# A change to a kernel

A Trainium2 kernel in raw Bass. Each change is traced through the code before it is run; then its result is given, and at the end why.

## The inputs

From the reference program:

~~~python
D_MODEL = 1024
BATCH = 1
SEQ = 256
DEPTH = 1
CHUNK = 64
PLE_DIM = 256
BRANCH_WIDTH = D_MODEL // 2
N_BRANCH = 4
SG_BLOCK = 128
SG_GROUPS = 4
SG_WIDTH = BRANCH_WIDTH
GLA_HEADS = 4
GLA_DK = 64
GLA_DV = BRANCH_WIDTH // GLA_HEADS
GLA_RANK = 16
GLA_TAU = 16.0
ATT_HEADS = 8
ATT_HD = BRANCH_WIDTH // ATT_HEADS
ATT_BAND = 9
MAX_REL = 256
REL_TABLE = CHUNK + MAX_REL
CONV_WIDTH = BRANCH_WIDTH
CONV_K = 31
D_FF = 4 * D_MODEL
EPS = 1e-6
NEG_INF = -1e30
IN_SPLITS = (SG_WIDTH, SG_WIDTH,
             GLA_HEADS * GLA_DK, GLA_HEADS * GLA_DK, GLA_HEADS * GLA_DV, GLA_HEADS * GLA_DV, GLA_RANK,
             ATT_HEADS * ATT_HD, ATT_HEADS * ATT_HD, ATT_HEADS * ATT_HD,
             CONV_WIDTH, CONV_WIDTH)
IN_COLS = 2 * SG_WIDTH + 2 * GLA_HEADS * GLA_DK + 2 * GLA_HEADS * GLA_DV + GLA_RANK + 3 * ATT_HEADS * ATT_HD + 2 * CONV_WIDTH
M_HEADS = 4
M_HEAD_DIM = 128
M_WIDTH = M_HEADS * M_HEAD_DIM
M_CONV = 4
M_CHUNK = 64
A_HEADS = 8
A_HEAD_DIM = 64
N_MOD = 6
def setup_inputs(seed=0):
    out = dict(first_inputs(seed))
    for name, value in second_inputs(seed + 1).items():
        if name != "x":
            out[name + "_2"] = value
    return out
def setup_inputs(seed=0):
    import zlib
    import numpy as np
    out = dict(_drawn_inputs(seed))
    spreads = {}
    factors = {'sg_ln_g': 4.262,
     'sg_ln_b': 8.0,
     'gla_b_a': 4.42,
     'gla_norm_g': 3.788,
     'conv_dw_b': 4.11,
     'conv_ln_g': 3.356,
     'conv_ln_b': 8.0,
     'b_gate': 8.0,
     'norm3_g': 8.0,
     'b_ple_gate': 8.0,
     'ada_b_2': 2.75,
     'norm1_g_2': 8.0,
     'norm2_g_2': 8.0,
     'normf_g_2': 26.611,
     'conv_b_2': 175.21,
     'm_norm_g_2': 31.552}
    for name, (base, spread) in spreads.items():
        noise = np.random.default_rng([zlib.crc32(name.encode()), seed]).standard_normal(out[name].shape)
        drawn = base * np.exp(spread * noise) if base else spread * noise
        out[name] = jnp.asarray(drawn.astype(out[name].dtype))
    for name, factor in factors.items():
        out[name] = (out[name] * factor).astype(out[name].dtype)
    return out
~~~

## The kernel

This version passes the check below. Parts that the changes do not touch are left out, as marked.

~~~python
from contextlib import ExitStack
import numpy as np
import concourse.bass as bass
from concourse import mybir
F32 = mybir.dt.float32
F32R = mybir.dt.float32r
I32 = mybir.dt.int32
ALU = mybir.AluOpType
ACT = mybir.ActivationFunctionType
AXX = mybir.AxisListType.X
D = 1024
T = 256
KD = 8
SLAB = 8
NRAW = 5
NHL = 4
EPS = 1e-6
NEG = -1e30
FF2 = 2816
NF2 = FF2 // 128
TWO_PI = 6.283185307179586
def plan():
# ... lines 23 to 38 left out
        f("w_gate", (0, n), 0, 8, 8)
        f("w_branch", (0, n), 0, 8, 4)
    f("w_out", (0,), 0, 8, 8)
    f("w_ff1", (0,), 0, 32, 8)
    f("w_ff2", (0,), 0, 8, 32)
    f("w_ple", (0,), 0, 8, 2)
    f("w_ple_gate", (0,), 0, 8, 8)
    f("w_in_2", (0,), 0, 4, 8)
    f("w_in_2", (0,), 512, 4, 8)
    f("w_in_2", (0,), 2048, 1, 8)
    t("w_in_2", (0,), 1024, 512, 8)
    f("w_in_2", (0,), 2056, 8, 8)
    t("w_in_2", (0,), 3080, 512, 8)
    f("w_in_2", (0,), 1536, 4, 8)
    f("w_in_2", (0,), 3592, 16, 8)
    f("p_mlstm_2", (0,), 0, 8, 4)
    f("p_moba_2", (0,), 0, 8, 4)
    f("w_out_2", (0,), 0, 8, 8)
    for j in range(0, NF2, 2):
        f("w_gate_2", (0,), 128 * j, 2, 8)
        f("w_up_2", (0,), 128 * j, 2, 8)
    f("w_down_2", (0,), 0, 8, NF2)
    return p
NAMES = (["v", "gv", "gk", "cg", "ca", "ga", "u", "gq", "gr", "aq", "ak", "av",
          "gt0", "br0", "gt1", "br1", "gt2", "br2", "gt3", "br3", "wo", "ff1", "ff2", "ple", "pg",
          "mq0", "mq1", "mif", "mv", "aqk", "av2", "mo", "gab", "pm", "pa", "wo2"]
         + [f"{a}{j}" for j in range(NF2 // 2) for a in ("zg", "zu")] + ["dn"])
WIDE = ("mq0", "zg0", "zu0")
UNNORMED = ("v", "gv", "gk")
AFTER_VECTOR = ("br3", "wo", "ff2", "pa", "wo2", "dn") + tuple(f"zu{j}" for j in range(1, NF2 // 2))
ASIDE = {("gv", 1): 4}
def main_banks():
    out, n = {}, 0
    for name, (kind, w, lead, c0, m, K) in zip(NAMES, plan()):
        for p in range(2 if kind == "T" else -(-m // 2)):
            if (name, p) in ASIDE:
                out[name, p] = ASIDE[name, p]
            else:
                out[name, p] = n % 3
                n += 1
    return out
LIMIT = {("w_in", 2560): 2576, ("w_in_2", 2048): 2056}
def n_units():
    n = 0
    for kind, w, lead, c0, m, k in plan():
        n += m * k if kind == "F" else (m // 128) * k
    return n
def n_slabs():
    return -(-n_units() // SLAB)
def columns():
    off, at = {}, 0
    for name, n in (("n1g", 8), ("n2g", 8), ("n3g", 8), ("fg", 8), ("m1g", 8), ("m2g", 8), ("mfg", 8),
                    ("bgate", 32), ("bple", 8), ("clg", 4), ("clb", 4), ("cb", 4), ("cw", 124), ("glag", 4),
                    ("bmi", 1), ("bmqk", 8), ("baqk", 8), ("bav", 4), ("bmo", 4), ("bgab", 16),
                    ("c2w", 32), ("c2b", 8), ("mng", 4), ("adab", 48), ("c", 8), ("eps", 1), ("eps2", 1), ("freq", 1)):
        off[name] = at
        at += n
    return off, at
MATS = {"U": 0, "I": 128, "TRI": 256, "RT": 384, "IND": 512, "CM": 514}
NMAT = 514 + 384
def events():
    out, u = {}, 0
    for name, (kind, w, lead, c0, m, K) in zip(NAMES, plan()):
        ev = []
        if kind == "F":
            for p in range(-(-m // 2)):
                n = min(2, m - 2 * p)
                for i in range(n * K):
                    u += 1
                    if u % SLAB == 0 and i < n * K - 1:
                        ev.append(("slab", u / SLAB - 1))
                ev += [("pair", p), ("slab", u / SLAB - 1)]
        else:
            for k in range(K):
                u += m // 128
                if k == K - 1:
                    ev += [("pair", 0), ("pair", 1)]
                if u % SLAB == 0:
                    ev.append(("slab", u / SLAB - 1))
        out[name] = ev
    return out
def slab_ends():
    out, u = {}, 0
    for name, (kind, w, lead, c0, m, K) in zip(NAMES, plan()):
        if kind == "F":
            for p in range(-(-m // 2)):
                u += min(2, m - 2 * p) * K
                if u % SLAB == 0:
                    out[name, p] = u // SLAB - 1
        else:
            u += m // 128 * K
            if u % SLAB == 0:
                out[name, 0] = out[name, 1] = u // SLAB - 1
    return out
ADA = [66, 68, 70, 72, 74, 77, 79, 81] + [97 + i * 13 // 10 for i in range(40)]
SUMS = [ADA[8 * b + 7] + 2 for b in range(6)]
STEPS = {
    "r1": ([3], [4], [3, 5]),
    "xa": ([], [5, 6, 7, 8, 9], [5, 6, 7, 8]),
    "sg": ([14, 14], [8, 11, 12, 15, 16, 22, 24, 25, 26], [9, 23, 24]),
    "gla": ([19, 25, 28, 30, 32, 32, 34, 39], [20, 22, 24, 27, 29, 31, 36, 38, 41, 43],
            [20, 21, 22, 25, 33, 34, 37, 39, 42]),
    "att": ([n for h in range(4) for n in (44 + 6 * h, 48 + 6 * h, 50 + 6 * h)],
            [n for h in range(4) for n in (45 + 6 * h, 47 + 6 * h, 51 + 6 * h)],
            [n for h in range(4) for n in (45 + 6 * h, 48 + 6 * h, 50 + 6 * h)]),
    "conv": ([73, 77], [*(n for n in range(18, 72) if n not in (36, 41, 63, 64)), 75, 79, 80, 81, 82, 83],
             [73, 75, 77, 79, 80, 81, 82]),
    "trig": ([], [98, 100, 102, 104, 106, 108], [104, 110]),
    "ada": ([], ADA, [58]),
    "sums": (SUMS, [n + 1 for n in SUMS] + [SUMS[5] + 3], []),
    "r2": ([98], [96, 100, 101], [98]),
    "xb": ([], [173, 173, 174, 174, 174], [173, 173, 174, 174]),
    "emb": ([], [165, 167, 169], [165, 167, 169]),
    "A": ([183], [177, 178, 181, 186], [175, 178, 180, 184]),
    "final": ([], [202, 206, 210, 214], []),
    "ifg": ([180, 186], [181, 185, 187], [182, 183]),
    "rope": ([186, 188, 190, 192], [187, 189, 191, 193], []),
    "mlstm": ([n + i for n in (190, 202) for i in (1, 3, 5, 7, 9)],
              [190, 192, 194, 198, 201, 202, 204, 204, 206, 210, 213, 213, 214],
              [192, 195, 197, 199, 202, 204, 207, 209, 211, 213]),
    "att2": ([n for h in range(4) for n in (194 + 6 * h, 198 + 6 * h, 200 + 6 * h)],
             [n for h in range(4) for n in (195 + 6 * h, 197 + 6 * h, 201 + 6 * h)],
             [n for h in range(4) for n in (195 + 6 * h, 198 + 6 * h, 200 + 6 * h)]),
    "mfin": ([], [175], [175]),
    "mconv": ([], [*range(177, 189)], [180, 183, 186, 189]),
    "r4": ([232.5], [], []),
    "x4": ([], [234, 235, 235, 235, 235], [234, 235, 235, 235]),
    "zfin": ([], [236, 237, 238], [236, 237]),
}
TAPS = [3] * 24 + [2] * 26
class Signal:
    def __init__(self, h):
        self.h, self.n, self.value, self.fixed = h, 0, {}, False
    def up(self, *name, by=1):
        self.n += by
        for each in (name if isinstance(name[0], tuple) else (name,)):
            self.value[each] = self.n
        return self.h, by
    def at(self, *name):
        return self.h, self.value[name] if self.fixed else 0
    def has(self, *name):
        return name in self.value
class Waiting:
    def __init__(self, engine):
        self.engine, self.seen = engine, {}
    def wait_ge(self, h, value):
        if self.seen.get(h.name, 0) < value:
            self.seen[h.name] = value
            self.engine.wait_ge(h, value)
class Silent:
    def __getattr__(self, name):
        return self
    def __call__(self, *args, **kw):
        return self
def build(nc, A, out):
    ctx = ExitStack()
    COFF, NCOL = columns()
    PLAN = dict(zip(NAMES, plan()))
    NS = n_slabs()
    EVENTS, ENDS = events(), slab_ends()
    steps = [{}, {}, {}]
    for name, after in STEPS.items():
        for of, each in zip(steps, after if isinstance(after, tuple) else (after,) * 3):
            for n in each:
                of.setdefault(n, []).append(name)
    pe_steps, v_steps, s_steps = steps
    sp_steps = {}
    for n in ADA:
        sp_steps.setdefault(n, []).append("ada")
    with ctx:
        def sb(name, shape, dt=F32, c=ctx):
            return c.enter_context(nc.sbuf_tensor(name, shape, dt))
        every = []
        def signals(names):
            of = [Signal(ctx.enter_context(nc.semaphore(name))) for name in names.split()]
            every.extend(of)
            return of
        raw = sb("raw", [128, NRAW, SLAB * 128])
        whi = sb("whi", [128, NHL, SLAB * 128], F32R)
        wlo = sb("wlo", [128, NHL, SLAB * 128], F32R)
        cols = sb("cols", [128, NCOL])
        mats = sb("mats", [128, NMAT])
        ones = sb("ones", [128, 128])
        cosT = sb("cosT", [128, T])
        sinT = sb("sinT", [128, T])
        H = sb("H", [128, KD, T])
        Ahi = sb("Ahi", [128, KD, T], F32R)
        Alo = sb("Alo", [128, KD, T], F32R)
        mod = sb("mod", [128, 48])
        modg = sb("modg", [128, 24])
        shb = sb("shb", [128, 8])
        spare = sb("spare", [128, 1])[:, :]
        t512 = [sb(f"t512_{i}", [128, 512]) for i in range(2)]
        nrm = sb("nrm", [128, 5 * T])
        acc, aw, std = nrm[:, 0:T], nrm[:, T:2 * T], nrm[:, 2 * T:3 * T]
        rbc, rbc2 = nrm[:, 3 * T:4 * T], nrm[:, 4 * T:5 * T]
        hv = [t512[i][:, j * T:(j + 1) * T] for i in range(2) for j in range(2)]
        banks = [ctx.enter_context(nc.psum_tensor(f"bank{i}", [128, 512], F32)) for i in range(8)]
        p1 = ExitStack()
        s1 = lambda name, shape, dt=F32: sb(name, shape, dt, p1)
        TB = s1("TB", [128, 8, 384])
        bc1 = s1("bc1", [128, 1792])
        sgw = s1("sgw", [128, 4, 128])
        wa2 = s1("wa2", [16, 256])
        gates = s1("gates", [128, 8, T])
        merged = s1("merged", [128, 8, T])
        u_t = merged[:, 0:4, :]
        vt = merged[:, 4:8, :].rearrange("p (a b) t -> p a (b t)", a=2)
        Yhi = [s1(f"Yhi{i}", [128, 4, T], F32R) for i in range(3)]
        Ylo = [s1(f"Ylo{i}", [128, 4, T], F32R) for i in range(3)]
        St = s1("St", [128, 4, 2, 128])
        Zhi, Zlo = (Yhi[1], Yhi[2]), (Ylo[1], Ylo[2])
        gk = s1("gk", [128, 2, 256])
        gv = s1("gv", [128, 2, 512])
        gq = s1("gq", [128, 2, T])
        gr = s1("gr", [128, 4, T])
        aT = nrm[:, 0:T]
        la = s1("la", [128, 2, 256])
        lb = s1("lb", [128, 2, 256])
        aq = s1("aq", [128, 4, T])
        ak = s1("ak", [128, 4, T])
        av = s1("av", [128, 2, 512])
        ypad = s1("ypad", [128, 4, 30 + T])
        cv = s1("cv", [128, 4, T])
        cg = s1("cg", [128, 4, T])
        dec = s1("dec", [128, 2, 4])
        stat = s1("stat", [128, 16])
        scr = s1("scr", [128, 1024])
        P1 = s1("P1", [128, 2, 384])
        stat2 = s1("stat2", [128, 16])
        p1.close()
        p2 = ExitStack()
        s2 = lambda name, shape, dt=F32: sb(name, shape, dt, p2)
        Fhi = s2("Fhi", [128, 32, T], F32R)
        Flo = s2("Flo", [128, 32, T], F32R)
        Bhi = s2("Bhi", [128, 2, T], F32R)
        araw = s2("araw", [128, 3, 1024])
        aacc0 = s2("aacc0", [128, 1024])
        aacc1 = s2("aacc1", [128, 1024])
        Blo = s2("Blo", [128, 2, T], F32R)
        ple = s2("ple", [128, 8, T])
        ftmp = s2("ftmp", [128, 512])
        p2.close()
        posi, ki = ple[:, 0, :].bitcast(I32), ple[:, 1, :].bitcast(I32)
        ang, kf, pT = ple[:, 2, :], ple[:, 3, :], ple[:, 4:6, :]
        g2, csil = modg[:, 16:24], shb
        aacc = (aacc0, aacc1)
        aw2 = nrm[:, 0:2 * T]
        xb_ = Fhi[:, :, :].rearrange("p a t -> p (a t)")[:, 0:16 * (T + 2)].rearrange("p (h k t) -> p h k t", h=2, k=8)
        hib, lob = xb_[:, 0], xb_[:, 1]
        p3 = ExitStack()
        s3 = lambda name, shape, dt=F32: sb(name, shape, dt, p3)
        Mhi, Mlo = s3("Mhi", [128, 8, T], F32R), s3("Mlo", [128, 8, T], F32R)
        s3("gap", [128, 32])
        bc2 = s3("bc2", [128, 512])
        mpad = s3("mpad", [128, 8, 3 + T])
        mqk = s3("mqk", [128, 8, T])
        mv = s3("mv", [128, 2, 512])
        mo = s3("mo", [128, 4, T])
        ifg = s3("ifg", [128, T])
        ift = s3("ift", [128, 2, 8])
        lf = s3("lf", [128, 2, 4])
        bcum = s3("bcum", [128, 2, 4])
        rcol = s3("rcol", [128, 2, 4])
        a8 = s3("a8", [128, 8, T])
        a8r = s3("a8r", [128, 2, T])
        av2 = s3("av2", [128, 2, 512])
        diag = s3("diag", [128, 2, 2, 128])
        Wt = s3("Wt", [128, 2, 384])
        Wp = s3("Wp", [128, 2, 384])
        mst = s3("mst", [128, 2, 16])
        P3 = s3("P3", [128, 2, 2, 384])
        stat3 = s3("stat3", [128, 16])
        Yahi, Yalo = s3("Yahi", [128, 4, T], F32R), s3("Yalo", [128, 4, T], F32R)
        Ymhi, Ymlo = s3("Ymhi", [128, 4, T], F32R), s3("Ymlo", [128, 4, T], F32R)
        hsc = s3("hsc", [128, 2, 2, T])
        mg2 = a8
        p3g = ExitStack()
        gab = sb("gab", [128, 16, T], F32, p3g)
        p3g.close()
        hi0, lo0 = s3("hi0", [128, 8, T + 2], F32R), s3("lo0", [128, 8, T + 2], F32R)
        p3.close()
        p4 = ExitStack()
        Uhi = sb("Uhi", [128, NF2, T], F32R, p4)
        Ulo = sb("Ulo", [128, NF2, T], F32R, p4)
        sg_ = sb("sg_", [128, 2, 512], F32, p4)
        p4.close()
        def col(name, i=0, p=slice(0, 128)):
            return cols[p, COFF[name] + i:COFF[name] + i + 1]
        def mat(name, n=128):
            return mats[:, MATS[name]:MATS[name] + n]
        ident = mat("I")
        pairv = lambda b: b[:, :].rearrange("p (j t) -> p j t", j=2)
        flat = lambda t, p: t[:, 2 * p:2 * p + 2, :].rearrange("p a t -> p (a t)")
        half = lambda j: slice(j * T, (j + 1) * T)
        TT = ((0, 0, 128), (1, 128, 384))
        pbuf = [(P1[:, 0, :], nrm[:, T:T + 384]), (P1[:, 1, :], nrm[:, T + 384:T + 768])]
        pbuf2 = [(P3[:, 0, 0, :], P3[:, 0, 1, :]), (P3[:, 1, 0, :], P3[:, 1, 1, :])]
        raw_in = signals(" ".join(f"raw{i}" for i in range(NRAW)))
        first_in = signals("first0 first1")
        x_in = signals("x0 x1 x2 x3")
        ar_in = signals("ar0 ar1 ar2")
        g1_in, cols_in, mats_in, bc1_in, sgw_in, wa2_in, tb_in, pos_in, pT_in, bc2_in, stored = signals(
            "g1 cols_l mats_l bc1_l sgw_l wa2_l tb_l pos_l pT_l bc2_l stored")
        hi, lo_v, mm, drained_s, drained_v = signals("hi lo_v mm drained_s drained_v")
        sq, added, summed, root, rstd = signals("sq added summed root rstd")
        ones_v, pad_g, sgm_g, tbm_g, mpad_g = signals("ones_v pad_g sgm_g tbm_g mpad_g")
        xh_s, xh_v = signals("xh_s xh_v")
        xa_m, xa_s, xa_v = signals("xa_m xa_s xa_v")
        xb_m, xb_s, xb_v = signals("xb_m xb_s xb_v")
        x4_m, x4_s, x4_v = signals("x4_m x4_s x4_v")
        ga_s, ga_v = signals("gain_s gain_v")
        ah_s, ah_v = signals("ahead_s ahead_v")
        xf_s, xf_v, xu_m, xu_s, xu_v = signals("xf_s xf_v xu_m xu_s xu_v")
        emb_s, emb_v, emb_m = signals("emb_s emb_v emb_m")
        conv_v, conv_s, conv_pe = signals("conv_v conv_s conv_pe")
        sg_v, sg_s, sg_pe = signals("sg_v sg_s sg_pe")
        gla_v, gla_s, gla_pe = signals("gla_v gla_s gla_pe")
        att_v, att_s, att_pe = signals("att_v att_s att_pe")
        att2_v, att2_s, att2_pe = signals("att2_v att2_s att2_pe")
        gate_s, merge_v, merge_s = signals("gate_s merge_v merge_s")
        res_v, trig_v, trig_s = signals("res_v trig_v trig_s")
        ada_v, ada_s, ada_pe, red_v, mod_v, mod_s = signals("ada_v ada_s ada_pe red_v mod_v mod_s")
        r2_v, aw_v, aw_pe, aw_s, rb_v = signals("r2_v aw_v aw_pe aw_s rb_v")
        shift_s, shift_v, mqk_v, mqk_s = signals("shift_s shift_v mqk_v mqk_s")
        fin_v, fin_s, ifg_v, ifg_s, ifg_pe = signals("fin_v fin_s ifg_v ifg_s ifg_pe")
        ml_v, ml_s, ml_pe, rope_v, rope_pe = signals("ml_v ml_s ml_pe rope_v rope_pe")
        mo_s, gab_s, merge2_v, merge2_s = signals("mo_s gab_s merge2_v merge2_s")
        zg_v, zg_s, fg_s, out_v = signals("zg_v zg_s fg_s out_v")
        def landed(s):
            return raw_in[s % NRAW].at(s)
        def low(s):
            return lo_v.at(s)
        main = {of: banks[n] for of, n in main_banks().items()}
        def drained(name, p):
            return (drained_s if drained_s.has(name, p) else drained_v).at(name, p)
        def sync_program(sp):
            w = Waiting(sp)
            def load_slab(s):
                if s >= NRAW:
                    w.wait_ge(*hi.at(s - NRAW))
                    w.wait_ge(*low(s - NRAW))
                sp.dma_start(raw[:, s % NRAW, :], A["stream"][s]).then_inc(*raw_in[s % NRAW].up(s, by=16))
            def fetch(n):
                if n < 48:
                    if n >= 3:
                        w.wait_ge(*ada_v.at(n - 3))
                    else:
                        w.wait_ge(*gla_s.at("hi", 3))
                        w.wait_ge(*gla_v.at("lo", 3))
                        w.wait_ge(*gla_pe.at("o", 1))
                    sp.dma_start(araw[:, n % 3, :], A["ada"][n % 8, :, (n // 8) * 1024:(n // 8) * 1024 + 1024]
                                 ).then_inc(*ar_in[n % 3].up(n, by=16))
            def ada():
                fetch(0)
                fetch(1)
                for n in range(48):
                    fetch(n + 2)
                    yield
            tasks = {"ada": ada()}
            def load_x(p):
                sp.dma_start(H[:, 2 * p:2 * p + 2, :], A["xT"][:, 2 * p:2 * p + 2, :]).then_inc(*x_in[p].up("in", by=16))
            load_x(0)
            for q in range(2):
                c = slice(q * 512, q * 512 + 512)
                sp.dma_start(raw[:, 0, c], A["stream"][0][:, c]).then_inc(*first_in[q].up("in", by=16))
                if q == 0:
                    load_x(1)
            load_slab(1)
            load_x(2)
            load_x(3)
            load_slab(2)
            sp.dma_start(cols[:, 8:NCOL], A["cols"][:, 8:NCOL]).then_inc(*cols_in.up("in", by=16))
            load_slab(3)
            load_slab(4)
            sp.dma_start(mats[:, :], A["mats"]).then_inc(*mats_in.up("in", by=16))
            for s in range(5, 7):
                load_slab(s)
            for name in NAMES:
                if name == "gq":
                    sp.dma_start(TB[:, :, :], A["TB"]).then_inc(*tb_in.up("in", by=16))
                if name == "ff1":
                    w.wait_ge(*mm.at("wo", 3))
                    sp.dma_start(posi, A["pos"]).then_inc(*pos_in.up("in", by=16))
                    sp.dma_start(pT, A["pT"]).then_inc(*pT_in.up("in", by=16))
                if name == "mq0":
                    w.wait_ge(*mm.at("pg", 3))
                    w.wait_ge(*aw_v.at(3))
                    sp.dma_start(bc2[:, :], A["bc2"]).then_inc(*bc2_in.up("in", by=16))
                for what, n in EVENTS[name]:
                    if what == "pair":
                        continue
                    for s in ((7, 8) if n == 1 else (n + 7,)):
                        if n >= 1 and n == int(n) and s < NS:
                            load_slab(int(s))
                    for task in sp_steps.get(n, ()):
                        if task in tasks:
                            next(tasks[task], None)
                    if n == 7:
                        sp.dma_start(bc1[:, :], A["bc1"]).then_inc(*bc1_in.up("in", by=16))
                        sp.dma_start(sgw[:, :, :], A["sgw"]).then_inc(*sgw_in.up("in", by=16))
                        sp.dma_start(wa2[:, :], A["wa2"]).then_inc(*wa2_in.up("in", by=16))
            for p in range(4):
                w.wait_ge(*out_v.at(p))
                sp.dma_start(out[:, 2 * p:2 * p + 2, :], H[:, 2 * p:2 * p + 2, :]).then_inc(*stored.up(p, by=16))
            w.wait_ge(*stored.at(3))
        def tensor_program(pe):
            w = Waiting(pe)
            def total(tag, b):
                w.wait_ge(*ones_v.at("set"))
                w.wait_ge(*added.at(tag, 3))
                pe.matmul(banks[b][:, 0:T], ones[:, :], acc, start=True, stop=True).then_inc(*summed.up(tag))
            def r1():
                w.wait_ge(*ones_v.at("set"))
                w.wait_ge(*added.at("r1", 3))
                for tt in range(2):
                    for j in range(2):
                        i = pe.matmul(banks[5][:, tt:tt + 1], t512[0][:, j * T + tt * 128:j * T + tt * 128 + 128],
                                      ones[:, 0:1], start=j == 0, stop=j == 1)
                i.then_inc(*summed.up("r1c"))
                for j in range(2):
                    i = pe.matmul(banks[3][:, 0:T], ones[:, :], t512[0][:, half(j)], start=j == 0, stop=j == 1)
                i.then_inc(*summed.up("r1"))
                yield
            def conv():
                w.wait_ge(*att_v.at("lo", 3))
                for ct in range(4):
                    w.wait_ge(*conv_v.at("tap", 30, ct))
                    i = pe.matmul(banks[3][:, 0:T], ones[:, :], cv[:, ct, :], start=ct == 0, stop=ct == 3)
                i.then_inc(*conv_pe.up("mean"))
                yield
                w.wait_ge(*conv_s.at("sq"))
                for ct in range(4):
                    i = pe.matmul(banks[3][:, 0:T], ones[:, :], ypad[:, ct, 0:T], start=ct == 0, stop=ct == 3)
                i.then_inc(*conv_pe.up("var"))
            def sg():
                for gp in range(2):
                    b = banks[(4, 7)[gp]]
                    w.wait_ge(*sgm_g.at("set"))
                    w.wait_ge(*sg_v.at("done", 1))
                    w.wait_ge(*drained("gv", 1))
                    for j in range(2):
                        g = 2 * gp + j
                        for n in range(2):
                            i = pe.matmul(b[:, j * 256 + n * 128:j * 256 + n * 128 + 128],
                                          vt[:, n, g * 128:(g + 1) * 128], sgw[:, g, :], start=True, stop=True)
                    i.then_inc(*sg_pe.up(gp))
                    yield
            def gla():
                w.wait_ge(*drained_v.at("ga", 0))
                w.wait_ge(*wa2_in.at("in"))
                for tt in range(2):
                    i = pe.matmul(banks[5][:, tt * 256:(tt + 1) * 256], aT[0:16, tt * 128:(tt + 1) * 128], wa2[:, :],
                                  start=True, stop=True)
                i.then_inc(*gla_pe.up("z"))
                yield
                w.wait_ge(*mats_in.at("in"))
                w.wait_ge(*gla_v.at("la"))
                for tt in range(2):
                    i = pe.matmul(banks[5][:, tt * 256:(tt + 1) * 256], mat("U"), la[:, tt, :], start=True, stop=True)
                i.then_inc(*gla_pe.up("U"))
                for pr in range(2):
                    for tt in range(2):
                        i = pe.matmul(banks[6][:, 4 * pr + 2 * tt:4 * pr + 2 * tt + 2],
                                      la[:, tt, pr * 128:(pr + 1) * 128], mat("IND", 2), start=True, stop=True)
                i.then_inc(*gla_pe.up("IND"))
                yield
                w.wait_ge(*drained("gv", 1))
                w.wait_ge(*gla_v.at("kd"))
                w.wait_ge(*gla_s.at("dec"))
                for c in range(4):
                    tt, ps = c // 2, slice(64 * (c % 2), 64 * (c % 2) + 64)
                    b = banks[(5, 6, 7, 5)[c]]
                    if c == 2:
                        w.wait_ge(*sg_v.at("add", 1, 1))
                    if c == 3:
                        w.wait_ge(*gla_v.at("state", 0))
                    for pr in range(2):
                        i = pe.matmul(b[:, pr * 256:(pr + 1) * 256], lb[ps, tt, pr * 128:(pr + 1) * 128],
                                      gv[ps, tt, pr * 256:(pr + 1) * 256], start=True, stop=True)
                    i.then_inc(*gla_pe.up("c", c))
                    if c % 2:
                        yield
                for hf in range(2):
# ... lines 523 to 589 left out
            def r2():
                total("r2", 3)
                yield
            def normed():
                w.wait_ge(*added.at("A", 3))
                for j in range(2):
                    i = pe.matmul(banks[7][:, 0:T], ones[:, :], t512[0][:, half(j)], start=j == 0, stop=j == 1)
                i.then_inc(*summed.up("A"))
                yield
            def ifg_task():
                w.wait_ge(*drained("mif", 0))
                for tt in range(2):
                    i = pe.transpose(banks[3][:, tt * 128:tt * 128 + 128], ifg[:, tt * 128:(tt + 1) * 128], ident)
                i.then_inc(*ifg_pe.up("t"))
                yield
                w.wait_ge(*ifg_v.at("lf"))
                b = banks[3]
                pe.matmul(b[:, 0:4], mat("TRI"), lf[:, 0, :], start=True, stop=True)
                pe.matmul(b[:, 4:8], mat("TRI"), lf[:, 1, :], start=True, stop=False)
                pe.matmul(b[:, 4:8], ones[:, :], lf[:, 0, :], start=False, stop=True).then_inc(*ifg_pe.up("b"))
# ... lines 610 to 652 left out
            def rope():
                for p in range(4):
                    b = banks[5 + p % 2]
                    w.wait_ge(*drained("aqk", p))
                    if p >= 2:
                        w.wait_ge(*rope_v.at("m", p - 2))
                    for j in range(2):
                        i = pe.matmul(b[:, j * T:(j + 1) * T], mat("RT"), a8[:, 2 * p + j, :], start=True, stop=True)
                    i.then_inc(*rope_pe.up(p))
                    yield
# ... lines 663 to 698 left out
            def r4():
                total("r4", 3)
                yield
# ... lines 702 to 780 left out
            def bank(name, p):
                if (name, p) in ASIDE:
                    return banks[ASIDE[name, p]]
                if len(held) >= 3:
                    w.wait_ge(*drained(*held[-3]))
                held.append((name, p))
                return banks[(len(held) - 1) % 3]
            def weights(n=1):
                nonlocal u
                s, o = u // SLAB, u % SLAB
                if o == 0:
                    w.wait_ge(*hi.at(s))
                    w.wait_ge(*low(s))
                u += n
                at = slice(o * 128, (o + n) * 128)
                return whi[:, s % NHL, at], wlo[:, s % NHL, at]
            def tick():
                for task in pe_steps.get(u / SLAB - 1, ()):
                    if task in tasks:
                        next(tasks[task], None)
# ... lines 801 to 882 left out
        def vector_program(v):
            w = Waiting(v)
            lows = set()
            def low_part(s):
                if s >= NS or s in lows:
                    return
                lows.add(s)
                w.wait_ge(*hi.at(s))
                if s >= NHL:
                    w.wait_ge(*mm.at("slab", s - NHL))
                v.tensor_tensor(wlo[:, s % NHL, :], raw[:, s % NRAW, :], whi[:, s % NHL, :].bitcast(F32),
                                ALU.subtract).then_inc(*lo_v.up(s))
            def add_squares(tag, p, t):
                w.wait_ge(*sq.at(tag, p))
                if p:
                    w.wait_ge(*added.at(tag, p - 1))
                    v.tensor_tensor(acc, acc, t[:, 0:T], ALU.add).then_inc(*added.up(tag, p, 0))
                    w.wait_ge(*added.at(tag, p, 0))
                    v.tensor_tensor(acc, acc, t[:, T:2 * T], ALU.add).then_inc(*added.up((tag, p)))
                else:
                    v.tensor_tensor(acc, t[:, 0:T], t[:, T:2 * T], ALU.add).then_inc(*added.up((tag, p)))
            def reciprocal(tag, dst):
                w.wait_ge(*root.at(tag))
                v.reciprocal(dst, std).then_inc(*rstd.up(tag))
# ... lines 907 to 920 left out
                def rest(k):
                    w.wait_ge(*s_.at(k))
                    v.scalar_tensor_tensor(out=Alo[:, k, :], in0=hv[k % 4], scalar=shift(k),
                                           in1=Ahi[:, k, :].bitcast(F32), op0=ALU.add, op1=ALU.subtract
                                           ).then_inc(*v_.up(k))
# ... lines 926 to 935 left out
            def r1():
                w.wait_ge(*root.at("r1c"))
                v.reciprocal(stat[:, 10:12], stat[:, 8:10]).then_inc(*rstd.up("r1c"))
                reciprocal("r1", rbc)
                yield
            def xa():
                w.wait_ge(*rstd.at("r1"))
                yield from split_x(lambda k: col("n1g", k), rbc, xa_m, xa_s, xa_v,
                                   lambda k: Ahi[:, k, :], lambda k: Alo[:, k, :])
# ... lines 945 to 1090 left out
            def weigh(hp, buf, st, v_, s_):
                for hf in range(2):
                    w.wait_ge(*s_.at("x", hp, hf))
                    v.reciprocal(st[:, 8 * hf + 6:8 * hf + 8], st[:, 8 * hf + 4:8 * hf + 6]
                                 ).then_inc(*v_.up("r", hp, hf))
                for hf in range(2):
                    w.wait_ge(*v_.at("r", hp, hf))
                    for j, x, y in TT:
                        i = v.tensor_scalar(buf[hf][0][:, x:y], buf[hf][0][:, x:y],
                                            st[:, 8 * hf + 6 + j:8 * hf + 7 + j], None, ALU.mult)
                    i.then_inc(*v_.up("w", hp, hf))
            def att():
                w.wait_ge(*tbm_g.at("set"))
                for hp in range(4):
                    scores(hp, 4, pbuf, stat2, lambda h: TB[:, h, :], att_v, att_s, att_pe)
                    yield
                    weigh(hp, pbuf, stat2, att_v, att_s)
                    yield
                    w.wait_ge(*att_s.at("hi", hp))
                    v.tensor_tensor(Ylo[1][:, hp, :], banks[3][:, 0:T], Yhi[1][:, hp, :].bitcast(F32), ALU.subtract
                                    ).then_inc(*att_v.up("lo", hp))
                    yield
            def att2():
                for hp in range(4):
                    scores(hp, 5, pbuf2, stat3, lambda h: mat("CM", 384), att2_v, att2_s, att2_pe, 0.125)
                    yield
                    weigh(hp, pbuf2, stat3, att2_v, att2_s)
                    yield
                    w.wait_ge(*att2_s.at("hi", hp))
                    v.tensor_tensor(Yalo[:, hp, :], t512[1 - hp % 2][:, 0:T], Yahi[:, hp, :].bitcast(F32),
                                    ALU.subtract).then_inc(*att2_v.up("lo", hp))
                    yield
# ... lines 1123 to 1190 left out
            def r2():
                fg = cols[:, COFF["fg"]:COFF["fg"] + 8]
                v.tensor_tensor(g2, fg, fg, ALU.mult).then_inc(*mod_v.up("fg2"))
                w.wait_ge(*mod_v.at("fg2"))
                v.tensor_scalar(g2, g2, EPS, None, ALU.add).then_inc(*mod_v.up("g2"))
                yield
                reciprocal("r2", rbc)
                yield
                w.wait_ge(*rstd.at("r2"))
                v.tensor_tensor(rbc2, rbc, rbc, ALU.mult).then_inc(*r2_v.up("sq"))
                yield
            def xb():
                w.wait_ge(*rb_v.at("rb"))
                yield from split_shifted(lambda k: modg[:, k:k + 1], lambda k: mod[:, k:k + 1], rbc2, xb_m, xb_s, xb_v)
            def x4():
                w.wait_ge(*rstd.at("r4"))
                yield from split_shifted(lambda k: modg[:, 8 + k:9 + k], lambda k: mod[:, 24 + k:25 + k], rbc,
                                         x4_m, x4_s, x4_v)
            def normed():
                w.wait_ge(*sq.at("A", 1))
                v.tensor_tensor(t512[0][:, :], t512[0][:, :], t512[1][:, :], ALU.add).then_inc(*added.up("A", 1))
                yield
                for p in (2, 3):
                    w.wait_ge(*added.at("A", p - 1))
                    w.wait_ge(*sq.at("A", p))
                    v.tensor_tensor(t512[0][:, :], t512[0][:, :], t512[1][:, :], ALU.add).then_inc(*added.up("A", p))
                    yield
                reciprocal("A", rbc)
                yield
            def final():
                w.wait_ge(*rstd.at("A"))
                for k in range(8):
                    v.scalar_tensor_tensor(out=H[:, k, :], in0=H[:, k, :], scalar=col("fg", k), in1=rbc,
                                           op0=ALU.mult, op1=ALU.mult).then_inc(*res_v.up("fin", k))
                    if k % 2:
                        yield
            def emb():
                for p in range(4):
                    ahead("pg", p, lambda k: modg[:, k:k + 1], hib, lob)
                    weighted(p)
                    yield
# ... lines 1232 to 1266 left out
            def mlstm():
                sc = float(np.float32(128 ** -0.5))
                HF = range(2)
                def diagonals(hp):
                    for i in HF:
                        h = 2 * hp + i
                        if hp:
                            w.wait_ge(*ml_pe.at("b", hp - 1, i))
                        for tt in range(2):
                            k = v.tensor_scalar(diag[:, i, tt, :], ident, rcol[:, tt, h:h + 1], None, ALU.mult)
                        k.then_inc(*ml_v.up("d", hp, i))
# ... lines 1278 to 1377 left out
            def mfin():
                fin_b(0)
                fin_b(1)
                yield
            def zfin():
                yield from fin_zu()
# ... lines 1384 to 1386 left out
            def scaled_low(k, g, hi_, lo_, tile=None):
                return v.scalar_tensor_tensor(out=lo_[:, k, 0:T], in0=H[:, k if tile is None else tile, :], scalar=g,
                                              in1=hi_[:, k, 0:T].bitcast(F32), op0=ALU.mult, op1=ALU.subtract)
            def gain(tag, p, of):
                w.wait_ge(*(drained_v if tag == "wo" else res_v).at(tag, p))
                for k in (2 * p, 2 * p + 1):
                    w.wait_ge(*ga_s.at(tag, k))
                    scaled_low(k, col(of, k), Ahi, Alo).then_inc(*ga_v.up((tag, k)))
            def ahead(tag, p, g, hi_, lo_):
                w.wait_ge(*(drained_v if tag == "wo2" else res_v).at(tag, p))
                for k in (2 * p, 2 * p + 1):
                    w.wait_ge(*ah_s.at(tag, k))
                    scaled_low(k, g(k), hi_, lo_).then_inc(*ah_v.up((tag, k)))
            def shift(tag, src, hi_, lo_):
                for c in (T, T + 1):
                    w.wait_ge(*shift_s.at(tag, c))
                    v.tensor_tensor(lo_[:, :, c], src, hi_[:, :, c].bitcast(F32), ALU.subtract
                                    ).then_inc(*shift_v.up(tag, c))
            def weighted(p):
                if p:
                    w.wait_ge(*sq.at("aw", p))
                    if p > 1:
                        w.wait_ge(*aw_v.at(p - 1))
                    else:
                        w.wait_ge(*summed.at("r3"))
                    v.tensor_tensor(aw2, araw[:, 0, 512:1024] if p == 1 else aw2, araw[:, p % 2, 512:1024], ALU.add
                                    ).then_inc(*aw_v.up(p))
# ... lines 1414 to 1430 left out
            def fin_b(p):
                w.wait_ge(*mm.at("mq0", p))
                bs = [main["mq0", p], banks[4 + p]]
                for j in range(2):
                    v.tensor_tensor(mpad[:, 2 * p + j, 3:3 + T], bs[j][:, 0:T], rbc2, ALU.mult
                                    ).then_inc(*fin_v.up("m", p, j))
                for j in range(2):
                    i = v.tensor_tensor(shb[:, 2 * p + j:2 * p + j + 1], bs[j][:, T:T + 1], col("bmqk", 2 * p + j),
                                        ALU.add)
                i.then_inc(*drained_v.up(("mq0", p)))
            def fin_zg():
                w.wait_ge(*mm.at("zg0", 0))
                bs = [main["zg0", 0], banks[4]]
                for j in range(2):
                    v.tensor_tensor(sg_[:, 0, half(j)], bs[j][:, 0:T], rbc, ALU.mult)
                for j in range(2):
                    i = v.tensor_copy(shb[:, j:j + 1], bs[j][:, T:T + 1])
                i.then_inc(*drained_v.up(("zg0", 0)))
# ... lines 1449 to 1468 left out
            def low_u(j):
                w.wait_ge(*xu_s.at(j))
                v.tensor_tensor(flat(Ulo, j), sg_[:, j % 2, :], flat(Uhi, j).bitcast(F32), ALU.subtract
                                ).then_inc(*xu_v.up(j))
# ... lines 1473 to 1587 left out
            def first_low(k):
                w.wait_ge(*x_in[k // 2].at("in"))
                w.wait_ge(*xh_s.at(k))
                scaled_low(k % 4, col("n1g", k), Yhi[1 + k // 4], Ylo[1 + k // 4], k).then_inc(*xh_v.up(k))
# ... lines 1592 to 1623 left out
            def high_part(s):
                if s >= NS or s in highs:
                    return
                highs.add(s)
                w.wait_ge(*landed(s))
                if s >= NHL:
                    w.wait_ge(*mm.at("slab", s - NHL))
                a.activation(whi[:, s % NHL, :], raw[:, s % NRAW, :], ACT.Copy).then_inc(*hi.up(s))
            def square(tag, p, t):
                a.activation(t, H[:, 2 * p:2 * p + 2, :], ACT.Square).then_inc(*sq.up((tag, p)))
            def square_root(tag, b):
                w.wait_ge(*cols_in.at("in"))
                w.wait_ge(*summed.at(tag))
                a.activation(std, banks[b][:, 0:T], ACT.Sqrt, scale=1.0 / D, bias=col("eps")).then_inc(*root.up(tag))
            def split_x(m_, s_, hi_):
                for k in range(8):
                    w.wait_ge(*m_.at(k))
                    a.activation(hi_(k), hv[k % 4], ACT.Copy).then_inc(*s_.up(k))
                    if k % 2:
                        yield
            def split_shifted(shift, m_, s_):
                for k in range(8):
                    w.wait_ge(*m_.at(k))
                    a.activation(Ahi[:, k, :], hv[k % 4], ACT.Identity, bias=shift(k)).then_inc(*s_.up(k))
                    if k % 2:
                        yield
# ... lines 1650 to 1662 left out
            def xa():
                yield from split_x(xa_m, xa_s, lambda k: Ahi[:, k, :])
# ... lines 1665 to 1726 left out
            def exps(hp, buf, st, v_, s_):
                for hf in range(2):
                    w.wait_ge(*v_.at("n", hp, hf))
                    for j, x, y in TT:
                        i = a.activation(buf[hf][0][:, x:y], buf[hf][0][:, x:y], ACT.Exp,
                                         bias=st[:, 8 * hf + 2 + j:8 * hf + 3 + j],
                                         accum_out=st[:, 8 * hf + 4 + j:8 * hf + 5 + j])
                    i.then_inc(*s_.up("x", hp, hf))
            def turned(hp, bank0, buf, s_, pe_):
                for hf in range(2):
                    w.wait_ge(*pe_.at("t", hp, hf))
                    if hp:
                        w.wait_ge(*pe_.at("o", hp - 1, hf))
                    a.activation(buf[hf][1], banks[bank0 + hf][:, 0:384], ACT.Copy).then_inc(*s_.up("p", hp, hf))
            def att():
                for hp in range(4):
                    exps(hp, pbuf, stat2, att_v, att_s)
                    yield
                    turned(hp, 6, pbuf, att_s, att_pe)
                    yield
                    w.wait_ge(*att_pe.at("o", hp, 1))
                    a.activation(Yhi[1][:, hp, :], banks[3][:, 0:T], ACT.Copy).then_inc(*att_s.up("hi", hp))
                    yield
# ... lines 1750 to 1763 left out
            def trig():
                for dst, shift, name in ((sinT, 0.0, "sin"), (cosT, float(np.float32(np.pi / 2)), "cos")):
                    w.wait_ge(*trig_v.at("angle", shift))
                    a.activation(dst[:, :], dst[:, :], ACT.Sin).then_inc(*trig_s.up(name))
                    yield
            def ada():
                a.activation(csil[:, :], cols[:, COFF["c"]:COFF["c"] + 8], ACT.Silu).then_inc(*ada_s.up("c"))
                yield
            def r2():
                square_root("r2", 3)
                w.wait_ge(*mod_v.at("g2"))
                a.activation(g2, g2, ACT.Sqrt).then_inc(*mod_s.up("g2"))
                yield
            def xb():
                yield from split_shifted(lambda k: mod[:, k:k + 1], xb_m, xb_s)
            def x4():
                yield from split_shifted(lambda k: mod[:, 24 + k:25 + k], x4_m, x4_s)
            def emb():
                for p in range(4):
                    ahead("pg", p, lambda k: modg[:, k:k + 1], hib)
                    w.wait_ge(*mod_s.at("g2"))
                    if p >= 2:
                        w.wait_ge(*aw_v.at(p - 1))
                    for j in range(2):
                        i = a.activation(araw[:, p % 2, 512 + j * T:512 + (j + 1) * T], H[:, 2 * p + j, :], ACT.Square,
                                         scale=g2[:, 2 * p + j:2 * p + j + 1])
                    i.then_inc(*sq.up("aw", p))
                    yield
            def normed():
                w.wait_ge(*xb_v.at(7))
                square("A", 0, t512[0][:, :])
                square("A", 1, t512[1][:, :])
                yield
                for p in (2, 3):
                    w.wait_ge(*added.at("A", p - 1))
                    square("A", p, t512[1][:, :])
                    yield
                w.wait_ge(*rb_v.at("rb"))
                square_root("A", 7)
                yield
            def mconv():
                for p in range(4):
                    w.wait_ge(*mqk_v.at(p, 3, 1))
                    m = mqk[:, 2 * p:2 * p + 2, :]
                    a.activation(m, m, ACT.Silu).then_inc(*mqk_s.up(p))
                    yield
            def ifg_task():
                w.wait_ge(*ifg_v.at("ift"))
                a.activation(lf[:, :, :], ift[:, :, 4:8], ACT.Abs).then_inc(*ifg_s.up("abs"))
                w.wait_ge(*ifg_s.at("abs"))
                a.activation(lf[:, :, :], lf[:, :, :], ACT.Exp, scale=-1.0).then_inc(*ifg_s.up("exp"))
                yield
                w.wait_ge(*ifg_s.at("exp"))
                a.activation(lf[:, :, :], lf[:, :, :], ACT.Ln, bias=1.0).then_inc(*ifg_s.up("ln"))
                yield
# ... lines 1819 to 1847 left out
            def mfin():
                for p in range(2):
                    w.wait_ge(*drained_v.at("mq0", p))
                    for j in range(2):
                        m = mpad[:, 2 * p + j, 3:3 + T]
                        i = a.activation(m, m, ACT.Identity, bias=shb[:, 2 * p + j:2 * p + j + 1])
                    i.then_inc(*fin_s.up(p))
                yield
            def zfin():
                w.wait_ge(*drained_v.at("zg0", 0))
                for j in range(2):
                    g = sg_[:, 0, half(j)]
                    i = a.activation(g, g, ACT.Silu, bias=shb[:, j:j + 1])
                i.then_inc(*zg_s.up("g0"))
                yield
                w.wait_ge(*zg_v.at(0))
                a.activation(flat(Uhi, 0), sg_[:, 0, :], ACT.Copy).then_inc(*xu_s.up(0))
                yield
# ... lines 1866 to 1868 left out
            def gain(tag, p, of):
                w.wait_ge(*(drained_v if tag == "wo" else res_v).at(tag, p))
                for k in (2 * p, 2 * p + 1):
                    a.activation(Ahi[:, k, :], H[:, k, :], ACT.Copy, scale=col(of, k)).then_inc(*ga_s.up((tag, k)))
            def ahead(tag, p, g, hi_):
                w.wait_ge(*(drained_v if tag == "wo2" else res_v).at(tag, p))
                w.wait_ge(*mod_v.at("gg"))
                for k in (2 * p, 2 * p + 1):
                    a.activation(hi_[:, k, 0:T], H[:, k, :], ACT.Copy, scale=g(k)).then_inc(*ah_s.up((tag, k)))
            def shift(tag, src, hi_):
                for c in (T, T + 1):
                    a.activation(hi_[:, :, c], src, ACT.Copy).then_inc(*shift_s.up(tag, c))
            def biased(name, p, b, dst, bias):
                w.wait_ge(*mm.at(name, p))
                for j in range(2):
                    i = a.activation(dst[:, 2 * p + j, :], b[:, half(j)], ACT.Identity, bias=col(bias[0], bias[1] + j))
                i.then_inc(*drained_s.up((name, p)))
            def copied(name, p, b, dst, f, **kw):
                w.wait_ge(*mm.at(name, p))
                a.activation(dst, b, f, **kw).then_inc(*drained_s.up((name, p)))
            def rows(name, p, dst, f):
                w.wait_ge(*rstd.at("r1c"))
                w.wait_ge(*mm.at(name, p))
                a.activation(dst, main[name, p][:, 0:PLAN[name][4]], f, scale=stat[:, 10 + p:11 + p]
                             ).then_inc(*drained_s.up((name, p)))
# ... lines 1894 to 2033 left out
            def first_high(k):
                w.wait_ge(*x_in[k // 2].at("in"))
                a.activation(Yhi[1 + k // 4][:, k % 4, :], H[:, k, :], ACT.Copy, scale=col("n1g", k)
                             ).then_inc(*xh_s.up(k))
# ... lines 2038 to 2086 left out
        for program, engine in programs:
            program(engine)
def _cols_of(v):
    v = np.asarray(v).reshape(-1)
    return v.reshape(-1, 128).T
def _arrays(x):
# ... lines 2093 to 2115 left out
    def put(name, v):
        c[:, off[name]:off[name] + v.shape[1]] = v
# ... lines 2118 to 2147 left out
    c[:, off["freq"]] = np.tile(inv, 4)
# ... lines 2149 to 2186 left out
def kernel(**inputs):
    import concourse.bacc as _bacc
    from concourse.bass_utils import run_bass_kernel_spmd as _run
    arrays = _arrays(inputs)
    nc = _bacc.Bacc("TRN2", target_bir_lowering=False, num_devices=1)
    A = {n: nc.dram_tensor("in_" + n, a.shape, mybir.dt.from_np(a.dtype), kind="ExternalInput").ap()
         for n, a in arrays.items()}
    o = nc.dram_tensor("out_0", (128, KD, T), F32, kind="ExternalOutput").ap()
    build(nc, A, o)
    r = _run(nc, [{"in_" + n: a for n, a in arrays.items()}], core_ids=[0])
    y = r.results[0]["out_0"]
    return np.ascontiguousarray(y.transpose(2, 1, 0).reshape(1, T, D))
~~~

## The check

Each version is built for the chip and then run in the instruction-level simulator with its race detector on. The run must end, and the outputs must be finite and agree with the reference within bounds. A version can fail by a data race, a semaphore race, a deadlock, NaN or inf, wrong values, a read of memory that it has not written, or a refusal by the build. The simulator fills memory that was never written with NaN and refuses most reads of bytes that still belong to an earlier tile.

## Change 1, to the kernel above

~~~diff
--- before.py
+++ after.py
@@ -236,6 +236,7 @@
         banks = [ctx.enter_context(nc.psum_tensor(f"bank{i}", [128, 512], F32)) for i in range(8)]
         p1 = ExitStack()
         s1 = lambda name, shape, dt=F32: sb(name, shape, dt, p1)
+        s1("gap1", [128, 32])
         TB = s1("TB", [128, 8, 384])
         bc1 = s1("bc1", [128, 1792])
         sgw = s1("sgw", [128, 4, 128])
@@ -269,6 +270,7 @@
         p1.close()
         p2 = ExitStack()
         s2 = lambda name, shape, dt=F32: sb(name, shape, dt, p2)
+        s2("gap2", [128, 32])
         Fhi = s2("Fhi", [128, 32, T], F32R)
         Flo = s2("Flo", [128, 32, T], F32R)
         Bhi = s2("Bhi", [128, 2, T], F32R)
@@ -288,6 +290,7 @@
         hib, lob = xb_[:, 0], xb_[:, 1]
         p3 = ExitStack()
         s3 = lambda name, shape, dt=F32: sb(name, shape, dt, p3)
+        s3("gap3", [128, 24])
         Mhi, Mlo = s3("Mhi", [128, 8, T], F32R), s3("Mlo", [128, 8, T], F32R)
         s3("gap", [128, 32])
         bc2 = s3("bc2", [128, 512])
@@ -319,6 +322,7 @@
         hi0, lo0 = s3("hi0", [128, 8, T + 2], F32R), s3("lo0", [128, 8, T + 2], F32R)
         p3.close()
         p4 = ExitStack()
+        sb("gap4", [128, 16], F32, p4)
         Uhi = sb("Uhi", [128, NF2, T], F32R, p4)
         Ulo = sb("Ulo", [128, NF2, T], F32R, p4)
         sg_ = sb("sg_", [128, 2, 512], F32, p4)
~~~

### Trace

1. Hunks in order.
 - Hunk 1: `s1("gap1", [128, 32])` puts 128 bytes per partition before `TB`, so every p1 tile moves up 128.
 - Hunk 2: `s2("gap2", [128, 32])` moves every p2 tile (`Fhi`, `Flo`, `Bhi`, `araw`, ...) up 128.
 - Hunk 3: `s3("gap3", [128, 24])` moves every p3 tile (`Mhi` to `lo0`) up 96.
 - Hunk 4: `gap4`, `[128, 16]`, moves `Uhi`, `Ulo`, `sg_` up 64.
 - No bank, semaphore, wait or instruction changes.

2. Does it still fit? Bytes per partition.
 - Fixed tiles: raw 20480, whi and wlo 32768, cols 377·4 = 1508, mats 3592, ones 512, cosT and sinT 2048, H 8192, Ahi and Alo 16384. Then mod, modg, shb and spare 324, t512 4096, nrm 5120. Total 95024.
 - p1: TB 12288, bc1 7168, sgw 2048, wa2 1024, gates 8192, merged 8192, Yhi and Ylo 24576, St 4096. The running sum is 67584.
 - Then gk 2048, gv 4096, gq 2048, gr 4096 (79872), la and lb 4096, aq, ak and av 12288 (96256). Then ypad 4576, cv and cg 8192, dec 32, stat 64, scr 4096, P1 3072, stat2 64. The sum is 116352.
 - 95024 + 116352 + 128 = 211504, against about 208 KiB = 212992. Rounding cols, mats and spare to 32 bytes adds about 80. It fits.

3. p1 against p2. All four stacks are closed one after another and start at one base.
 - Before the change `araw` is at 32768 + 32768 + 2048 = 67584 and runs to 79872, exactly gk, gv, gq, gr. `fetch` waits for `gla_s.at("hi", 3)`, `gla_v.at("lo", 3)` and `gla_pe.at("o", 1)`, which concern those tiles.
 - `aacc0` at 79872 covers la and lb; `aacc1` at 83968 covers aq.
 - Both stacks move by 128, so each overlap is unchanged byte for byte. Does `araw` now touch St or la? No: both edges move together.

4. p2 against p3. The offset is now relative: p2 +128, p3 +96, a slip of 32 bytes.
 - `xb_` views the first 16·(256+2)·4 = 16512 bytes of `Fhi`: `hib` takes 0 to 8256, `lob` 8256 to 16512.
 - In p3, Mhi + Mlo = 16384 and the old `gap` is 128, so `bc2` began at 16512, exactly the byte after `lob`.
 - New places: `lob` ends at 128 + 16512 = 16640. `bc2` starts at 96 + 16384 + 128 = 16608 and ends at 18656.
 - The overlap is 16608 to 16640, 32 bytes or 8 floats: `lob[:, 7, 250:258]` against `bc2[:, 0:8]`.
 - Would allocator rounding hide it? 96, 128 and 16512 are multiples of 32, so 32-byte rounding leaves it. Coarser rounding is not shown.

5. Is that overlap ordered?
 - The write to `bc2` is in `sync_program`, under `if name == "mq0"`: `w.wait_ge(*mm.at("pg", 3))`, `w.wait_ge(*aw_v.at(3))`, then `sp.dma_start(bc2[:, :], A["bc2"])`.
 - `lob` is written by vector `emb`: for p = 0, `ahead("pg", 0, ..., hib, lob)` writes k = 0, 1; p = 1 writes 2, 3; p = 3 writes k = 6, 7, columns 0:T. `weighted(3)` then raises `aw_v` 3. So columns 250 to 255 of k = 7 are written before the load is released.
 - The readers come later. `fin_b` takes the `mq0` banks at `0:T` and, for the shift, `T:T + 1`, which is the 258-column operand that `WIDE = ("mq0", ...)` names and that `ahead` and `shift` prepare. The product loop itself is left out, but this stage's operands are hib and lob.
 - The load waits for no `mm.at("mq0", ...)`. The stage's first product can only start after `ah_v` for its k, and k = 7 is among the last pieces ready. PE reads of `lob[:, 7, 250:258]` therefore fall near or after the DMA, with nothing between the two.
 - The Trainium skill says unsynchronised engines meet only through semaphores, and a DMA is no exception. None here orders the DMA write against the PE read. This is a data race; if the DMA lands first, table values also stand in for low parts.

6. Other slips, briefly.
 - `Mhi` at 96 and `Mlo` to 16480 against hib/lob from 128: still inside the region they replace after use, though 32 bytes lower.
 - Tiles above such as `mpad` (18656 on) lie over the rest of `Fhi`, used by ff2 before.
 - `P3` now covers 67168 to 73312, across the start of `araw` at 67712; both lie in the old neighbourhood, and the writers' waits are partly left out, so this is not settled.
 - p4 against p3: `Uhi` at 64 now slips by another 32. Its order against hi0/lo0 (from 93856) depends on sizes: Uhi and Ulo end at 64 + 45056 = 45120, sg_ at 49216, far below hi0. It overlaps mo and a8, read in parts left out.

7. Weighing. Space and the p1/p2 pairing hold. The 32-byte overlap of `bc2` with the tail of `lob` is met first, when the `mq0` stage begins, and no printed wait covers it. The likely first report is the race between the `bc2` load and accesses to `lob`; wrong values would be the consequence. Coarser allocator rounding is the remaining way out.

Verdict before the run: it fails with a data race (chance of passing: 7 in 100).

### Result

The version failed with a data race.

~~~text
RaceCondition: Single-core race (core 0)
WRITE(bc2) without proper synchronization with prior op READ(Fhi) which is PE instruction #4168, but this WRITE is only synchronized with PE instructions through #4122. The current op is SDMA packets on HWDGE queue of SP (qSPDynamicHW) engines 0,1,2,3,4,5,6,7,8,9,10,11,12,13,14,15 (#239 on engine 0).
Prior Instruction I-5845 :  PE Matmult out=[dt.float32@bank4_set:[[512, 128], [1, 258]]] in=[dt.float32r@Fhi_set+3870:[[8192, 128], [1, 258]], dt.float32r@whi_set+896:[[4096, 128], [1, 128]]] start_tensor_calc=False stop_tensor_calc=False tile_size=(128, 128) tile_position=(0, 0) 
Current Instruction I-685 :  SP DMACopy wait:S[aw_v]>=3 out=[dt.float32@bc2_set:[[512, 128], [1, 512]]] in=[dt.float32@in_bc2_set:[[512, 128], [1, 512]]] queue=qSPDynamicHW mode=Copy oob_is_err=True cce_op=AluOpType.bypass single_packet=False ant_dge_precooked=True  update:S[bc2_l]+=16
~~~

## Trying a fix

Steps 4 and 5 found this fault: `Fhi` offset 3870 is 15·258, `lob[:, 7, :]`, read by PE #4168; the `bc2` load, DMA #239, is ordered only through PE #4122. The fault is `gap3`'s 96 bytes beside `gap2`'s 128; `[128, 32]` realigns all of p3 with p2.

~~~diff
--- before.py
+++ after.py
@@ -291,5 +291,5 @@
         p3 = ExitStack()
         s3 = lambda name, shape, dt=F32: sb(name, shape, dt, p3)
-        s3("gap3", [128, 24])
+        s3("gap3", [128, 32])
         Mhi, Mlo = s3("Mhi", [128, 8, T], F32R), s3("Mlo", [128, 8, T], F32R)
         s3("gap", [128, 32])
~~~

`bc2` starts at 128 + 16384 + 128 = 16640, where `lob` ends, and p1, p2 and p3 again overlap as before the change. p3 ends near 110400, below p1's 116480, so space holds. The remaining risk is p4, now 64 bytes lower against p3: `Uhi`, `Ulo` and `sg_` meet slightly different bytes. Their first writes follow `zg0`, likely after the last uses of the tiles beneath, so the risk looks small. Chance of passing: 92 in 100.

The patched version passed the check.

The run confirms that `[128, 32]` for `gap3` clears the race; the patched version was not run on a chip. The patch cures the fault: the `bc2` load and `lob` share no byte, and no wait was added. It gives up only the 96-byte offset of p3. Widening the old `gap` to `[128, 40]` would also part the pair, leaving `Mhi` and `Mlo` slipped. That `zg0` makes p4 safe is partly a guess at left-out lines.

## Why change 1 failed

The deciding rule, that engines synchronize only through semaphores and that unsynced concurrent access to the same memory is a real hazard, is in the Trainium skill's overview page. Before the change p2 and p3 had the same offset, so `bc2` began on the byte after `lob`. That adjacency was the protection, not a wait. A chip would be exposed too: the DMA could replace low parts before PE reads them. Not run on a chip.

The trace in hindsight. The trace's forecast was right, and step 4 decided it. In step 5 the product loop is left out, so its reader was inferred, and the message confirms it.

Step 2 is false in "cols 377·4 = 1508": `columns()` sums to 380, so 1520 bytes and 95036 fixed, which still fits. Step 6 is false in "still inside the region": `Mhi` starts at 96, below `Fhi` at 128.

The result settles the rounding doubt of step 4. Step 3's "which concern those tiles" rests on left-out lines. The p4 slip against p3 stands in the patched version as well, at 64 bytes instead of 32, and the check passed with it. The slip of `P3` against `araw` is gone: both stacks sit at +128 there.

To carry over. When padding is added to tile stacks that reuse one base, compare the offsets of every pair of stacks and look for tiles that only touched end to end. There the byte boundary, not a wait, may be what keeps a DMA write off a tile still being read.
